# A change to a kernel

A Trainium2 kernel in Tile for eight cores. Each change is traced through the code before it is run; then its result is given, and at the end why.

## The inputs

From the reference program:

~~~python
D_MODEL = 1024
BATCH = 1
SEQ = 2048
DEPTH = 1
CHUNK = 64
D_MIX = D_MODEL
GLA_W = D_MIX // 2
GLA_HEADS = 4
GLA_DV = GLA_W // GLA_HEADS
GLA_DK = GLA_DV // 2
GLA_QK_W = GLA_HEADS * GLA_DK
GLA_GATE_RANK = 16
GLA_GATE_TAU = 16.0
HGRN_W = D_MIX // 4
HGRN_HEADS = 4
HGRN_DV = HGRN_W // HGRN_HEADS
HGRN_DK = 64
HGRN_QK_W = HGRN_HEADS * HGRN_DK
SB_W = D_MIX - GLA_W - HGRN_W
SB_HEADS = 4
SB_DH = SB_W // SB_HEADS
SB_BLOCK = 128
IN_WIDTHS = (GLA_QK_W, GLA_QK_W, GLA_W, GLA_GATE_RANK, GLA_W,
             HGRN_QK_W, HGRN_QK_W, HGRN_W, HGRN_W,
             SB_W, SB_W, SB_W, SB_W)
D_IN = sum(IN_WIDTHS)
EPS = 1e-6
kernel_name = 'hybrid_gla_hgrn2_stickbreaking_adaln'
_drawn_inputs = setup_float32
def setup_float32(seed: int = 0) -> dict:
    key = jax.random.key(0)
    ks = jax.random.split(key, 12)
    f32 = jnp.float32
    x = jax.random.normal(ks[0], (BATCH, SEQ, D_MODEL), f32)
    c = jax.random.normal(ks[1], (BATCH, D_MODEL), f32)
    w_ada = jax.random.normal(ks[2], (DEPTH, D_MODEL, 3 * D_MODEL), f32) * (0.5 * D_MODEL ** -0.5)
    b_ada = 0.02 * jax.random.normal(ks[3], (DEPTH, 3 * D_MODEL), f32)
    w_in = jax.random.normal(ks[4], (DEPTH, D_MODEL, D_IN), f32) * D_MODEL ** -0.5
    w_gla_gate2 = jax.random.normal(ks[5], (DEPTH, GLA_GATE_RANK, GLA_QK_W), f32) * GLA_GATE_RANK ** -0.5
    b_gla_gate = 0.1 * jax.random.normal(ks[6], (DEPTH, GLA_QK_W), f32)
    gla_norm_w = 1.0 + 0.1 * jax.random.normal(ks[7], (DEPTH, GLA_DV), f32)
    hgrn_lb_logits = jax.random.normal(ks[8], (DEPTH, HGRN_QK_W), f32)
    hgrn_norm_w = 1.0 + 0.1 * jax.random.normal(ks[9], (DEPTH, HGRN_DV), f32)
    w_out = jax.random.normal(ks[10], (DEPTH, D_MIX, D_MODEL), f32) * D_MIX ** -0.5
    final_norm_w = 1.0 + 0.1 * jax.random.normal(ks[11], (D_MODEL,), f32)
    return {'x': x, 'c': c, 'w_ada': w_ada, 'b_ada': b_ada, 'w_in': w_in,
            'w_gla_gate2': w_gla_gate2, 'b_gla_gate': b_gla_gate, 'gla_norm_w': gla_norm_w,
            'hgrn_lb_logits': hgrn_lb_logits, 'hgrn_norm_w': hgrn_norm_w,
            'w_out': w_out, 'final_norm_w': final_norm_w}
def setup_float32(seed=0):
    import zlib
    import numpy as np
    out = dict(_drawn_inputs(seed))
    spreads = {}
    factors = {'b_ada': 3.416, 'b_gla_gate': 7.649, 'gla_norm_w': 3.642, 'hgrn_norm_w': 4.916}
    for name, (base, spread) in spreads.items():
        noise = np.random.default_rng([zlib.crc32(name.encode()), seed]).standard_normal(out[name].shape)
        drawn = base * np.exp(spread * noise) if base else spread * noise
        out[name] = __import__('jax').numpy.asarray(drawn.astype(out[name].dtype))
    for name, factor in factors.items():
        out[name] = (out[name] * factor).astype(out[name].dtype)
    return out
def setup_inputs():
    return {k: jnp.asarray(v).astype(jnp.bfloat16) for k, v in setup_float32(0).items()}
~~~

## The kernel

This version passes the check below.

~~~python
import numpy as np
import ml_dtypes
from contextlib import ExitStack
from concourse import mybir, bass
from concourse.libnrt import PhysicalAddress, get_dma_mask_from_physical, logical_to_physical_core_id
BF = mybir.dt.bfloat16
F = mybir.dt.float32
A = mybir.ActivationFunctionType
O = mybir.AluOpType
G8 = [list(range(8))]
POOL = mybir.EngineType.Pool
NB = 8
EPS = 1e-6
def input_shard_spec():
    return {}
def _target(arm, dst):
    rank = arm.logical % 8
    pd = logical_to_physical_core_id(arm.logical - rank + dst, arm.node_id_4, trn_type="TRN2")
    pa = PhysicalAddress.from_phys(pd)
    return pa, get_dma_mask_from_physical(arm.pa.phys, pd)
def pair_exchange(tc, views, tiles, ns=500):
    outs = [t[:] for t in tiles]
    with tc.collective(replica_groups=G8, shared_outs=outs, sems=2) as cc:
        cc.remote_sem_update_broadcast(cc.sems[1])
        n = len(tiles)
        for arm in tc.SwitchCoreId([POOL], n=512):
            rank = arm.logical % 8
            pa, mask = _target(arm, rank ^ 1)
            for v in views(rank):
                cc.remote_dma(v, v, remote_sem=cc.sems[0], pid=pa.pnc, routing_id=pa.rid, dma_engine_mask=mask)
        cc.wait_inc(cc.sems[0], 16 * n, acquire=outs, expected_ns=ns)
        cc.wait_inc(cc.sems[1], 16, acquire=outs)
def gather_to_zero(tc, dst):
    got = dst[:, 1:8]
    with tc.collective(replica_groups=G8, shared_outs=[got], sems=2) as cc:
        cc.remote_sem_update_broadcast(cc.sems[1])
        for arm in tc.SwitchCoreId([POOL], n=512):
            rank = arm.logical % 8
            if rank == 0:
                total = 0
                for r in range(1, 8):
                    ps = logical_to_physical_core_id(arm.logical + r, arm.node_id_4, trn_type="TRN2")
                    total += bin(get_dma_mask_from_physical(ps, arm.pa.phys)).count("1")
                cc.wait_entry_barrier(synchronizes=[got])
                cc.wait_inc(cc.sems[0], total, acquire=[got], expected_ns=4000)
            else:
                pa, mask = _target(arm, 0)
                cc.remote_dma(dst[:, rank], dst[:, 0], remote_sem=cc.sems[0], pid=pa.pnc, routing_id=pa.rid, dma_engine_mask=mask)
        cc.wait_inc(cc.sems[1], 16, acquire=[got])
def kernel(tc, ins, outs):
    nc = tc.nc
    V, S, G, T, SY = nc.vector, nc.scalar, nc.gpsimd, nc.tensor, nc.sync
    x = ins["x"][0]
    w_in = ins["w_in"][0].rearrange("(k p) n -> p k n", p=128)
    w_ada = ins["w_ada"][0].rearrange("(k p) (j n) -> p j k n", p=128, j=3)
    w_out = ins["w_out"][0]
    out = outs[0][0]
    BFN = ml_dtypes.bfloat16
    r = np.arange(128)
    notstrict = (r[None, :] >= r[:, None]).astype(np.float32)
    one, zero = np.ones_like(notstrict), np.zeros_like(notstrict)
    nmask = np.stack([np.concatenate([notstrict, one], 1), np.concatenate([zero, notstrict], 1)], 0)
    causal = (r[:, None] <= r[None, :]).astype(np.float32)
    cst_d = nc.inline_tensor(np.concatenate([np.eye(128, dtype=np.float32), causal], 1).astype(BFN), name="cst_tab")
    msk_d = nc.inline_tensor(nmask.astype(BFN), name="msk_tab")
    sc = np.where(r < 64, 1 / 16.0, 1.0).astype(np.float32)
    col_d = nc.inline_tensor(np.stack([sc, -sc, 40 / sc, -40 / sc], 1).astype(np.float32), name="col_tab")
    with ExitStack() as es:
        P1 = es.enter_context(tc.sbuf_pool(name="p1", bufs=1))
        WK = es.enter_context(tc.sbuf_pool(name="wk", bufs=2))
        PS = es.enter_context(tc.psum_pool(name="ps", bufs=1))
        pw_cm = tc.sbuf_pool(name="pw", bufs=1)
        PW = pw_cm.__enter__()
        px_cm = tc.sbuf_pool(name="px", bufs=1, side="right")
        PX = px_cm.__enter__()
        def bank(tag, dt=F, n=512, name=None, m=128):
            return PS.tile([m, n], dt, name=name or tag, tag=tag, bufs={"z": 2, "pj": 2, "wp": 1, "av": 1, "gl": 2}[tag])
        S.preload_act_table_set("natural_log_exp_and_others")
        pid = nc.partition_id()
        par = pid % 2
        head = pid // 2
        PIECES = ((0, 4), (4, 4))
        def own_rows(t, s0, ns, a):
            tk = 16 * ns
            u = 128 // tk
            v = t[s0 * 256:(s0 + ns) * 256, :].rearrange("(s a u t) d -> a s u t d", a=2, u=u, t=tk)[a]
            return v[bass.ds(pid // u, 1), bass.ds(pid % u, 1)].rearrange("s u t d -> t (s u d)")
        cT = P1.tile([128, 8], BF, name="cT")
        SY.dma_start(out=cT[:], in_=ins["c"][0].rearrange("(k p) -> p k", p=128))
        wada = PW.tile([128, 3, 8, 128], BF, name="wada")
        for j in (1, 0, 2):
            SY.dma_start(out=wada[:, j], in_=w_ada[:, j, :, bass.ds(pid * 128, 128)])
        bada = P1.tile([128, 3], BF, name="bada")
        SY.dma_start(out=bada[:], in_=ins["b_ada"][0].rearrange("(j n) -> n j", j=3)[bass.ds(pid * 128, 128), :])
        cst = P1.tile([128, 256], BF, name="cst")
        SY.dma_start(out=cst[:], in_=cst_d[:, :])
        fnw = PW.tile([1, 1024], BF, name="fnw")
        SY.dma_start(out=fnw[:], in_=ins["final_norm_w"][:].unsqueeze(0))
        ident, caus = cst[:, 0:128], cst[:, 128:256]
        xv = x.rearrange("(i q p) d -> p q i d", q=2, p=128)
        xin = [PX.tile([128, 2, 1024], BF, name=f"xin{g}") for g in range(4)]
        def ldx(g):
            SY.dma_start(out=xin[g][:], in_=xv[:, bass.ds(par, 1), 2 * g:2 * g + 2, :].rearrange("p q i d -> p (q i) d"))
        ldx(0)
        ldx(1)
        nhalf = P1.tile([128, 8], F, name="nhalf")
        G.memset(nhalf[:], -0.5)
        ones = P1.tile([128, 128], BF, name="ones")
        G.memset(ones[:], 1.0)
        bgl = P1.tile([128, 1], F, name="bgl")
        G.memset(bgl[:], 0.0)
        rstm = P1.tile([128, 1024], BF, name="rstm")
        G.memset(rstm[:], 1.0)
        G.memset(rstm[:, ::128], 0.0)
        nm = P1.tile([128, 1024], BF, name="nm")
        G.memset(nm[:, 0:768], 0.0)
        nwc = P1.tile([128, 2], BF, name="nwc")
        G.memset(nwc[:], 1.0)
        zz = P1.tile([128, 512], BF, name="zz")
        G.memset(zz[:], 0.0)
        QK = P1.tile([128, 8, 1024], BF, name="QK")
        Qi, Ki, Q64, K64, Q32, K32, Qd, Kd = [QK[:, e, :] for e in (0, 1, 2, 3, 4, 5, 6, 7)]
        G.memset(QK[:, 2:6, :].bitcast(F), 0.0)
        So = P1.tile([128, 8, 192], BF, name="So")
        G.memset(So[:].bitcast(F), 0.0)
        def rsqrt(out_, in_, scale, n, m=128):
            G.tensor_scalar(out=out_, in0=in_, scalar1=scale, scalar2=EPS, op0=O.mult, op1=O.add)
            G.tensor_tensor(out=out_, in0=out_, in1=nhalf[0:m, 0:n], op=O.pow)
        epsc = P1.tile([128, 1], F, name="epsc")
        G.memset(epsc[:], EPS)
        def rsqrt_act(ap, scale, m=128):
            S.activation(out=ap, in_=ap, func=A.Ln, scale=scale, bias=epsc[0:m])
            S.activation(out=ap, in_=ap, func=A.Exp, scale=-0.5)
        cf = P1.tile([128, 8], F, name="cf")
        V.tensor_scalar(out=cf[:], in0=cT[:], scalar1=-40.0, scalar2=None, op0=O.max)
        ce = P1.tile([128, 8], F, name="ce")
        S.activation(out=ce[:], in_=cf[:], func=A.Exp, scale=-1.0)
        S.activation(out=ce[:], in_=ce[:], func=A.Ln, bias=1.0)
        S.activation(out=ce[:], in_=ce[:], func=A.Exp, scale=-1.0)
        ca = P1.tile([128, 8], BF, name="ca")
        V.tensor_tensor(out=ca[:], in0=cf[:], in1=ce[:], op=O.mult)
        pa = bank("gl", n=4, name="pa")
        for j in (1, 0, 2):
            for k in range(8):
                T.matmul(pa[:, j:j + 1], lhsT=wada[:, j, k, :], rhs=ca[:, k:k + 1], start=(k == 0), stop=(k == 7))
        ada1 = P1.tile([128, 3], F, name="ada1")
        V.tensor_tensor(out=ada1[:], in0=pa[:, 0:3], in1=bada[:], op=O.add)
        adar = P1.tile([128, 8, 3], F, name="adar")
        with tc.collective(replica_groups=G8, shared_outs=[adar[:]], sems=1) as cc:
            cc.remote_dma_broadcast_einops(adar[:], ada1[:], remote_sem=cc.sems[0], repeat="R p f -> S p R f")
            cc.wait_inc(cc.sems[0], 16, acquire=[adar[:]])
        scl = P1.tile([128, 8], F, name="scl")
        V.tensor_scalar(out=scl[:], in0=adar[:, :, 1], scalar1=1.0, scalar2=None, op0=O.add)
        shf = P1.tile([128, 8], F, name="shf")
        V.tensor_copy(shf[:], adar[:, :, 0])
        WF = PW.tile([128, 8, 512], BF, name="WF")
        WT = P1.tile([128, 8, 512], BF, name="WT")
        wl = PW.tile([128, 8, 16], BF, name="wl")
        def hold(ap):
            V.tensor_copy(ap, scl[0:1, 0:1])
        def ldw(t, c0, base, n):
            hold(t[0:1, 0, c0:c0 + 1])
            SY.dma_start(out=t[:, :, c0:c0 + n], in_=w_in[:, :, bass.ds(head * n + base, n)])
        SY.dma_start(out=wl[:], in_=w_in[:, :, 1024:1040])
        w2 = P1.tile([16, 64], BF, name="w2")
        SY.dma_start(out=w2[:], in_=ins["w_gla_gate2"][0][:, bass.ds(head * 64, 64)])
        bgb = P1.tile([64, 1], BF, name="bgb")
        SY.dma_start(out=bgb[:], in_=ins["b_gla_gate"][0][bass.ds(head * 64, 64)].unsqueeze(1))
        ldw(WF, 128, 256, 64)
        ldw(WF, 128 + 64, 2832, 64)
        ldw(WT, 448, 3088, 64)
        hold(xin[2][0:1, 0, 0:1])
        ldx(2)
        hold(xin[3][0:1, 0, 0:1])
        ldx(3)
        ldw(WF, 448, 2576, 64)
        ldw(WF, 256 + 64, 1808, 64)
        colt = P1.tile([128, 4], F, name="colt")
        SY.dma_start(out=colt[:], in_=col_d[:, :])
        sc_p, sc_n, cl_p, cl_n = colt[:, 0:1], colt[:, 1:2], colt[:, 2:3], colt[:, 3:4]
        ldw(WF, 0, 0, 64)
        ldw(WF, 64, 1552, 64)
        ldw(WT, 0, 512, 128)
        ldw(WT, 128, 2064, 64)
        ldw(WT, 192, 1040, 128)
        ldw(WT, 320, 2320, 64)
        ldw(WT, 384, 3344, 64)
        SY.dma_start(out=nm[:, 768:1024], in_=msk_d[bass.ds(par, 1), :, :].rearrange("a p n -> p (a n)"))
        G.tensor_copy(bgl[0:64, :], bgb[:])
        Wo = P1.tile([128, 4, 2, 1024], BF, name="Wo")
        hold(Wo[0:1, 0, 0, 0:1])
        hold(Wo[0:1, 0, 1, 0:1])
        V.tensor_copy(Wo[64:65, 0, 1, 0:1], scl[64:65, 0:1])
        SY.dma_start(out=Wo[:, :, 0, :], in_=w_out[0:512, :].rearrange("(h p) n -> p h n", p=128))
        SY.dma_start(out=Wo[0:64, :, 1, :], in_=w_out[512:768, :].rearrange("(h p) n -> p h n", p=64))
        SY.dma_start(out=Wo[64:128, :, 1, :], in_=w_out[768:1024, :].rearrange("(h p) n -> p h n", p=64))
        SY.dma_start(out=nwc[:, 0:1], in_=ins["gla_norm_w"][0].unsqueeze(1))
        SY.dma_start(out=nwc[0:64, 1:2], in_=ins["hgrn_norm_w"][0].unsqueeze(1))
        xres = []
        for (s0, ns) in PIECES:
            tk = 16 * ns
            t = P1.tile([2 * tk, 1024], BF, name=f"xres{s0}")
            for a in range(2):
                V.tensor_copy(t[a * tk:a * tk + 1, 0:1], scl[a * tk:a * tk + 1, 0:1])
                SY.dma_start(out=t[a * tk:(a + 1) * tk], in_=own_rows(x, s0, ns, a))
            xres.append(t)
        nwf = P1.tile([128, 2], F, name="nwf")
        G.tensor_copy(nwf[:], nwc[:])
        ss = P1.tile([128, 8], F, name="ss")
        rs8 = P1.tile([128, 8], F, name="rs8")
        def xnorm(g):
            for i in (2 * g, 2 * g + 1):
                sq = WK.tile([128, 1024], BF, name="sq", bufs=2)
                if i % 2 == 0:
                    S.activation(out=sq[:], in_=xin[g][:, i % 2, :], func=A.Square, accum_out=ss[:, i:i + 1])
                else:
                    V.scalar_tensor_tensor(out=sq[:], in0=xin[g][:, i % 2, :], scalar=1.0, in1=xin[g][:, i % 2, :], op0=O.mult, op1=O.mult, accum_out=ss[:, i:i + 1])
            rsqrt(rs8[:, 2 * g:2 * g + 2], ss[:, 2 * g:2 * g + 2], 1.0 / 1024, 2)
            for i in (2 * g, 2 * g + 1):
                V.tensor_scalar(out=xin[g][:, i % 2, :], in0=xin[g][:, i % 2, :], scalar1=rs8[:, i:i + 1], scalar2=None, op0=O.mult)
        xnorm(0)
        xnorm(1)
        hT = P1.tile([128, 8, 1024], BF, name="hT")
        def transp(hf):
            for kk in range(4):
                pt = bank(("z", "wp", "z", "av")[kk], BF, 1024, "pt")
                for u in range(2):
                    k = 2 * kk + u
                    for i in range(4):
                        T.transpose(pt[:, u * 512 + i * 128:u * 512 + (i + 1) * 128], xin[hf * 2 + i // 2][:, i % 2, k * 128:(k + 1) * 128], ident)
                for u in range(2):
                    k = 2 * kk + u
                    src = pt[:, u * 512:u * 512 + 512]
                    if u == 0:
                        V.tensor_scalar(out=hT[:, k, hf * 512:(hf + 1) * 512], in0=src, scalar1=scl[:, k:k + 1], scalar2=shf[:, k:k + 1], op0=O.mult, op1=O.add)
                    else:
                        S.activation(out=hT[:, k, hf * 512:(hf + 1) * 512], in_=src, func=A.Identity, scale=scl[:, k:k + 1], bias=shf[:, k:k + 1])
        def projF(c0, m, o0, hf):
            pp = bank("pj", name="pp")
            for k in range(8):
                T.matmul(pp[o0:o0 + m, :], lhsT=WF[:, k, c0:c0 + m], rhs=hT[:, k, hf * 512:(hf + 1) * 512], start=(k == 0), stop=(k == 7))
            return pp
        kG = P1.tile([128, 2, 1024], BF, name="kG")
        vA = P1.tile([128, 2, 8, 64], BF, name="vA")
        ka = P1.tile([128, 1024], BF, name="ka")
        qT = P1.tile([128, 1024], BF, name="qT")
        qq = P1.tile([128, 1024], BF, name="qq")
        yg = P1.tile([128, 1024], F, name="yg")
        qbf = P1.tile([128, 1024], BF, name="qbf")
        fnb = P1.tile([128, 1024], BF, name="fnb")
        gab = P1.tile([128, 1024], BF, name="gab")
        transp(0)
        wlT = PW.tile([16, 8, 128], BF, name="wlT")
        pl = bank("gl", BF, 1024, "pl", 16)
        for k in range(8):
            T.transpose(pl[:, k * 128:(k + 1) * 128], wl[:, k, :], ident)
        V.tensor_copy(wlT[:].rearrange("p k n -> p (k n)"), pl[:])
        pg = bank("gl", name="pg")
        for k in range(8):
            T.matmul(pg[:, k * 64:(k + 1) * 64], lhsT=wlT[:, k, :], rhs=w2[:], start=True, stop=True)
        V.tensor_copy(WF[:, :, 256:320], pg[:].rearrange("p (k n) -> p k n", k=8))
        xnorm(2)
        xnorm(3)
        def f_kc(hf):
            sl = slice(hf * 512, hf * 512 + 512)
            pp = projF(128, 128, 0, hf)
            V.tensor_copy(kG[64:128, bass.ds(par, 1), sl].rearrange("p a n -> p (a n)"), pp[64:128, :])
            S.copy(ka[0:64, sl], pp[0:64, :])
        def f_qc(hf):
            sl = slice(hf * 512, hf * 512 + 512)
            pp = projF(448, 64, 64, hf)
            S.copy(qT[64:128, sl], pp[64:128, :])
        def f_gate(hf):
            sl = slice(hf * 512, hf * 512 + 512)
            pp = projF(256, 128, 0, hf)
            V.tensor_scalar(out=yg[:, sl], in0=pp[:], scalar1=bgl[:], scalar2=None, op0=O.add)
        def f_q(hf):
            sl = slice(hf * 512, hf * 512 + 512)
            pp = projF(0, 128, 0, hf)
            S.mul(qq[0:64, sl], pp[0:64, :], 0.125)
            V.tensor_scalar(out=qbf[64:128, sl], in0=pp[64:128, :], scalar1=-40.0, scalar2=None, op0=O.max)
        def t_vc(hf):
            pp = bank("pj", n=256, name="pvc")
            for e in range(4):
                i = hf * 4 + e
                for k in range(8):
                    T.matmul(pp[:, e * 64:e * 64 + 64], lhsT=hT[:, k, i * 128:(i + 1) * 128], rhs=WT[:, k, 448:512], start=(k == 0), stop=(k == 7))
            V.tensor_copy(vA[:, bass.ds(par, 1), hf * 4:hf * 4 + 4, :].rearrange("p a i n -> p (a i n)"), pp[:])
        f_kc(0)
        t_vc(0)
        f_gate(0)
        f_q(0)
        transp(1)
        f_kc(1)
        t_vc(1)
        pair_exchange(tc, lambda rk: [kG[64:128, rk % 2, :], vA[:, rk % 2]], [kG, vA], 4000)
        f_qc(0)
        f_qc(1)
        f_gate(1)
        f_q(1)
        for n in range(2):
            pb = bank("gl", name="pb")
            T.matmul(pb[:], lhsT=ones[0:1, :], rhs=fnw[:, n * 512:n * 512 + 512], start=True, stop=True)
            S.copy(fnb[:, n * 512:(n + 1) * 512], pb[:])
            pb = bank("gl", name="pb")
            for q in range(4):
                dg = WK.tile([128, 128], BF, name="dg", bufs=4)
                V.tensor_scalar(out=dg[:], in0=ident, scalar1=adar[:, n * 4 + q, 2:3], scalar2=None, op0=O.mult)
                T.matmul(pb[:, q * 128:(q + 1) * 128], lhsT=ones[:], rhs=dg[:], start=True, stop=True)
            S.copy(gab[:, n * 512:(n + 1) * 512], pb[:])
        for h in range(4):
            for f in range(2):
                V.tensor_tensor(out=Wo[:, h, f], in0=Wo[:, h, f], in1=gab[:], op=O.mult)
        px_cm.__exit__(None, None, None)
        pw_cm.__exit__(None, None, None)
        PB = es.enter_context(tc.sbuf_pool(name="pb", bufs=1, reuse_waits="tile"))
        py_cm = tc.sbuf_pool(name="py", bufs=1, side="right", reuse_waits="tile")
        PY = py_cm.__enter__()
        t1 = PY.tile([128, 1024], F, name="t1")
        ab = PY.tile([128, 1024], F, name="ab")
        S.activation(out=ab[:], in_=yg[:], func=A.Abs)
        S.activation(out=ab[:], in_=ab[:], func=A.Exp, scale=-1.0)
        S.activation(out=ab[:], in_=ab[:], func=A.Ln, bias=1.0)
        S.activation(out=t1[64:128], in_=qbf[64:128], func=A.Exp, scale=-1.0)
        S.activation(out=t1[64:128], in_=t1[64:128], func=A.Ln, bias=1.0)
        sgq = PY.tile([128, 1024], BF, name="sgq")
        lastln = S.activation(out=sgq[64:128], in_=t1[64:128], func=A.Exp, scale=-1.0)
        lf = PY.tile([128, 1024], F, name="lf")
        V.scalar_tensor_tensor(out=lf[:], in0=yg[:], scalar=0.0, in1=ab[:], op0=O.min, op1=O.subtract)
        b = PY.tile([128, 1024], F, name="b")
        V.tensor_tensor_scan(out=b[:], data0=rstm[:], data1=lf[:], initial=0.0, op0=O.mult, op1=O.add)
        kGv = kG[64:128].rearrange("p a (i n) -> p i a n", n=128)
        tv = P1.tile([128, 8, 448], BF, name="tv")
        gt = tv[:, :, 192:448]
        gs = PB.tile([128, 8, 256], BF, name="gs")
        ot = PB.tile([128, 8, 256], BF, name="ot")
        def t_tok(i):
            pp = bank("pj", name="pv")
            for k in range(8):
                T.matmul(pp[:, 0:448], lhsT=hT[:, k, i * 128:(i + 1) * 128], rhs=WT[:, k, 0:448], start=(k == 0), stop=(k == 7))
            S.copy(tv[:, i, :], pp[:, 0:448])
        for i in range(8):
            t_tok(i)
        V.tensor_tensor(out=t1[64:128], in0=lf[64:128], in1=yg[64:128], op=O.subtract)
        b5 = b[:].rearrange("p (c t) -> p c t", t=32)
        G.tensor_tensor(out=ab[:].rearrange("p (c t) -> p c t", t=32), in0=b5, in1=b5[:, :, 15:16].broadcast_to([128, 32, 32]), op=O.subtract)
        def diff(eng, dd, m):
            n = 1024 // (2 * m)
            bb = b[:].rearrange("p (c t) -> p c t", t=2 * m)
            ref = bb[:, :, m - 1:m].broadcast_to([128, n, m])
            dv = dd[:].rearrange("p (c t) -> p c t", t=2 * m)
            eng.tensor_tensor(out=dv[:, :, m:], in0=bb[:, :, m:], in1=ref, op=O.subtract)
            eng.tensor_tensor(out=dv[:, :, :m], in0=ref, in1=bb[:, :, :m], op=O.subtract)
            return dd
        d32 = diff(G, lf, 32)
        S.activation(out=ka[64:128], in_=t1[64:128], func=A.Exp)
        V.tensor_tensor(out=qq[64:128], in0=qbf[64:128], in1=sgq[64:128], op=O.mult)
        dec = P1.tile([128, 2, 8], F, name="dec")
        def ddt():
            return WK.tile([128, 1024], F, name="dd", tag="dd", bufs=2)
        def ebt():
            return WK.tile([128, 1024], BF, name="eb", bufs=2)
        S.activation(out=dec[:, bass.ds(par, 1), :].rearrange("p a n -> p (a n)"), in_=b[:, 127::128], func=A.Exp, scale=sc_p)
        b3 = b[:].rearrange("p (c t) -> p c t", t=128)
        dd = ddt()
        V.tensor_tensor(out=dd[:].rearrange("p (c t) -> p c t", t=128), in0=b3[:, :, 127:128].broadcast_to([128, 8, 128]), in1=b3, op=O.subtract)
        eb = ebt()
        S.activation(out=eb[:], in_=dd[:], func=A.Exp, scale=sc_p)
        V.tensor_tensor(out=Ki, in0=ka[:], in1=eb[:], op=O.mult)
        kv = P1.tile([128, 2, 8, 128], BF, name="kv")
        for hf in range(2):
            pt = bank("gl", BF, 512, "ptk")
            for e in range(4):
                i = hf * 4 + e
                T.transpose(pt[:, e * 128:(e + 1) * 128], Ki[:, i * 128:(i + 1) * 128], ident)
            kt = WK.tile([128, 4, 128], BF, name="kt")
            V.tensor_copy(kt[:].rearrange("p e n -> p (e n)"), pt[:])
            pk = bank("pj", name="pk")
            for e in range(4):
                i = hf * 4 + e
                T.matmul(pk[0:64, e * 128:(e + 1) * 128], lhsT=kt[:, e, 0:64], rhs=tv[:, i, 0:128], start=True, stop=True)
                T.matmul(pk[64:128, e * 128:(e + 1) * 128], lhsT=kt[:, e, 64:128], rhs=tv[:, i, 128:256], start=True, stop=True)
            V.tensor_copy(kv[:, bass.ds(par, 1), hf * 4:hf * 4 + 4, :].rearrange("p a i n -> p (a i n)"), pk[:])
        pair_exchange(tc, lambda rk: [kv[:, rk % 2], dec[:, rk % 2]], [kv, dec])
        eb = ebt()
        S.activation(out=eb[:], in_=b[:], func=A.Exp, scale=sc_p)
        V.tensor_tensor(out=Qi, in0=qq[:], in1=eb[:], op=O.mult)
        def level(m, dd, Q, K):
            eb = ebt()
            S.activation(out=eb[:], in_=dd[:], func=A.Exp, scale=sc_p)
            ev = eb[:].rearrange("p (c t) -> p c t", t=2 * m)
            def vw(t):
                return t.rearrange("p (c t) -> p c t", t=2 * m)
            V.tensor_tensor(out=vw(Q)[:, :, m:], in0=vw(qq[:])[:, :, m:], in1=ev[:, :, m:], op=O.mult)
            V.tensor_tensor(out=vw(K)[:, :, :m], in0=vw(ka[:])[:, :, :m], in1=ev[:, :, :m], op=O.mult)
        level(64, diff(V, ddt(), 64), Q64, K64)
        level(32, d32, Q32, K32)
        dd = ab
        V.tensor_scalar(out=dd[:], in0=dd[:], scalar1=cl_p, scalar2=cl_n, op0=O.min, op1=O.max)
        eb = ebt()
        S.activation(out=eb[:], in_=dd[:], func=A.Exp, scale=sc_p)
        V.tensor_tensor(out=Qd, in0=qq[:], in1=eb[:], op=O.mult)
        eb = ebt()
        lastexp = S.activation(out=eb[:], in_=dd[:], func=A.Exp, scale=sc_n)
        lastg = V.tensor_tensor(out=Kd, in0=ka[:], in1=eb[:], op=O.mult)
        py_cm.__exit__(None, None, None)
        def gla(u, i0):
            ps = bank("gl", name="pst")
            rw = slice(u * 64, u * 64 + 64)
            T.matmul(ps[:], lhsT=zz[rw, 0:128], rhs=zz[rw, :], start=True, stop=True, skip_group_check=True)
            for e in range(4):
                c0 = (i0 + e) * 128
                pe = ps[:, e * 128:(e + 1) * 128]
                T.matmul(pe, lhsT=K64[rw, c0:c0 + 128], rhs=Q64[rw, c0:c0 + 128], start=False, stop=False, skip_group_check=True)
                for q in range(2):
                    d = c0 + q * 64
                    T.matmul(pe[q * 64:q * 64 + 64, q * 64:q * 64 + 64], lhsT=K32[rw, d:d + 64], rhs=Q32[rw, d:d + 64], start=False, stop=False, skip_group_check=True)
                for q in range(4):
                    d = c0 + q * 32
                    T.matmul(pe[q * 32:q * 32 + 32, q * 32:q * 32 + 32], lhsT=Kd[rw, d:d + 32], rhs=Qd[rw, d:d + 32], start=False, stop=(q == 3), skip_group_check=True, tile_position=(u * 64, q * 32))
            sT = PB.tile([128, 4, 128], BF, name=f"sT{u}_{i0}")
            V.tensor_tensor(out=sT[:], in0=ps[:].rearrange("p (e n) -> p e n", e=4), in1=caus.unsqueeze(1).broadcast_to([128, 4, 128]), op=O.mult)
            return sT
        rr = []
        def zrow(i):
            n = (2 * i + 2) * 128
            t = PB.tile([128, n + 4], F, name=f"rr{i}")
            G.memset(t[:, n:n + 1], 1.0)
            for lo in range(0, n, 512):
                w_ = min(512, n - lo)
                z = bank(("z", "pj")[(lo // 512) % 2], name="z")
                T.matmul(z[:, 0:w_], lhsT=qT[64:128, i * 128:i * 128 + 128], rhs=kGv[:, lo // 256:(lo + w_) // 256], start=True, stop=True)
                with tc.issue_after(lastexp.ins):
                    o = S.activation(out=t[:, lo:lo + w_], in_=z[:, 0:w_], func=A.Sigmoid, scale=-0.125)
            rr.append(t)
            return o
        def sb(i):
            n = (2 * i + 2) * 128
            cuts = [0, n] if n <= 1024 else [0, (n // 512) * 256, n]
            av = bank("av", n=64)
            left = 2 * i + 2
            t = rr[i]
            for c in range(len(cuts) - 2, -1, -1):
                lo, hi = cuts[c], cuts[c + 1]
                m = hi - lo
                if hi == n:
                    mk = nm[:, 1024 - m:1024][:, ::-1]
                else:
                    mk = nm[:, 0:1].broadcast_to([128, m])
                V.tensor_tensor_scan(out=t[:, lo:hi][:, ::-1], data0=t[:, lo:hi][:, ::-1], data1=mk, initial=t[:, hi:hi + 1], op0=O.mult, op1=O.max)
                w = PB.tile([128, 1024], BF, name="w", bufs=3)
                G.tensor_tensor(out=w[:, 0:m], in0=t[:, lo + 1:hi + 1], in1=t[:, lo:hi], op=O.subtract)
                wp = bank("wp" if i < 4 or c else "z", BF, 1024, name="wp")
                for o in range(0, m, 128):
                    T.transpose(wp[:, o:o + 128], w[:, o:o + 128], ident)
                wT = PB.tile([128, 1024], BF, name="wT", bufs=3)
                S.copy(wT[:, 0:m], wp[:, 0:m])
                for o in range(0, m, 128):
                    j = (lo + o) // 128
                    T.matmul(av[:], lhsT=wT[:, o:o + 128], rhs=vA[:, j % 2, j // 2, :], start=(left == 2 * i + 2), stop=(left == 1))
                    left -= 1
            S.copy(ot[:, i, 192:256], av[:])
        PG = es.enter_context(tc.sbuf_pool(name="pg", bufs=1, side="right", reuse_waits="tile"))
        Sf = PG.tile([128, 16, 128], F, name="Sf")
        G.memset(Sf[:, 0, :], 0.0)
        def gla_out(i0):
            po = bank("gl", name="po")[:].rearrange("p (a n) -> p a n", a=2)
            T.matmul(po.rearrange("p a n -> p (a n)"), lhsT=zz[0:1, 0:128], rhs=zz[0:1, :], start=True, stop=True, skip_group_check=True)
            s2 = WK.tile([128, 4], F, name="s2")
            for e in range(2):
                i = i0 + e
                T.matmul(po[:, e, 0:192], lhsT=Qi[:, i * 128:i * 128 + 128], rhs=So[:, i, :], start=False, stop=False, skip_group_check=True)
                T.matmul(po[:, e, 0:128], lhsT=scores[0, i // 4][:, i % 4, :], rhs=tv[:, i, 0:128], start=False, stop=True, skip_group_check=True)
                T.matmul(po[:, e, 128:192], lhsT=scores[1, i // 4][:, i % 4, :], rhs=tv[:, i, 128:192], start=False, stop=True, skip_group_check=True)
                jk = WK.tile([128, 128], BF, name="jk")
                S.activation(out=jk[:], in_=po[:, e, 0:128], func=A.Square, accum_out=s2[:, 2 * e:2 * e + 1])
                S.activation(out=jk[:, 0:64], in_=po[:, e, 128:192], func=A.Square, scale=float(2.0 ** 0.5), accum_out=s2[:, 2 * e + 1:2 * e + 2])
            rsqrt_act(s2[:], 1.0 / 128)
            for e in range(2):
                i = i0 + e
                V.scalar_tensor_tensor(out=ot[:, i, 0:128], in0=po[:, e, 0:128], scalar=s2[:, 2 * e:2 * e + 1], in1=gs[:, i, 0:128], op0=O.mult, op1=O.mult)
                V.scalar_tensor_tensor(out=ot[:, i, 128:192], in0=po[:, e, 128:192], scalar=s2[:, 2 * e + 1:2 * e + 2], in1=gs[:, i, 128:192], op0=O.mult, op1=O.mult)
        def states(c0, c1, hh):
            for c in range(c0, c1):
                V.scalar_tensor_tensor(out=Sf[:, c + 1, :], in0=Sf[:, c, :], scalar=dec[:, c % 2, c // 2:c // 2 + 1], in1=kv[:, c % 2, c // 2, :], op0=O.mult, op1=O.add)
            sfv = Sf[:].rearrange("p (i a) n -> p a i n", a=2)[:, bass.ds(par, 1)].rearrange("p a i n -> p (a i) n")
            s4 = slice(hh * 4, hh * 4 + 4)
            if 1:
                S.copy(So[0:64, s4, 0:128], sfv[0:64, s4])
                S.copy(So[64:128, s4, 128:192], sfv[64:128, s4, 0:64])
        def spread(p):
            s0, ns = PIECES[p]
            tk = 16 * ns
            OT = PG.tile([128, 2, ns, 128], BF, name=f"OT{p}")
            for i in range(ns):
                pt = bank("gl", BF, 256, "pto")
                for f in range(2):
                    T.transpose(pt[:, f * 128:f * 128 + 128], ot[:, s0 + i, f * 128:f * 128 + 128], ident)
                for f in range(2):
                    S.activation(out=OT[:, f, i, :], in_=pt[:, f * 128:f * 128 + 128], func=A.Copy, scale=nwf[:, f:f + 1])
            OR = PG.tile([128, 2, 8, tk], BF, name=f"OR{p}")
            with tc.collective(replica_groups=G8, shared_outs=[OR[:]], sems=1) as cc:
                for f in range(2):
                    cc.remote_dma_broadcast_einops(OR[:, f], OT[:, f].rearrange("p i (u t) -> p (i u) t", t=tk), remote_sem=cc.sems[0], rearrange="R p S f -> S p R f")
                cc.wait_inc(cc.sems[0], 32, acquire=[OR[:]], expected_ns=2500)
            return OR
        def finish(p, OR):
            s0, ns = PIECES[p]
            tk = 16 * ns
            m = 2 * tk
            res = WK.tile([m, 1024], F, name="res", tag="dd", bufs=2)
            for n in range(2):
                py = bank("pj", name="py", m=m)
                for h in range(4):
                    for f in range(2):
                        T.matmul(py[:], lhsT=OR[:, f, 2 * h:2 * h + 2, :].rearrange("p a t -> p (a t)"), rhs=Wo[:, h, f, n * 512:n * 512 + 512], start=(h + f == 0), stop=(h == 3 and f == 1))
                V.tensor_tensor(out=res[:, n * 512:n * 512 + 512], in0=py[:], in1=xres[p][:, n * 512:n * 512 + 512], op=O.add)
            sq = WK.tile([m, 1024], BF, name="sqo", tag="sq", bufs=2)
            rs = WK.tile([m, 1], F, name="rs")
            S.activation(out=sq[:], in_=res[:], func=A.Square, accum_out=rs[:])
            rsqrt_act(rs[:], 1.0 / 1024, m)
            gat = hT if p == 0 else QK
            V.scalar_tensor_tensor(out=gat[:, 0, :], in0=res[:], scalar=rs[:], in1=fnb[0:m], op0=O.mult, op1=O.mult)
            return gat
        def gather(p, gat):
            s0, ns = PIECES[p]
            tk = 16 * ns
            gather_to_zero(tc, gat)
            u = 128 // tk
            ov = out[s0 * 256:(s0 + ns) * 256, :].rearrange("(s a u t) d -> a s t u d", a=2, u=u, t=tk)
            for a in range(2):
                for sl in range(ns):
                    SY.dma_start(out=ov[a, sl], in_=gat[a * tk:(a + 1) * tk, sl * u:(sl + 1) * u, :])
        def sbgate(i0):
            V.tensor_tensor(out=ot[:, i0:i0 + 4, 192:256], in0=ot[:, i0:i0 + 4, 192:256], in1=gs[:, i0:i0 + 4, 192:256], op=O.mult)
        def sbgate(i0):
            V.tensor_tensor(out=ot[:, i0:i0 + 4, 192:256], in0=ot[:, i0:i0 + 4, 192:256], in1=gs[:, i0:i0 + 4, 192:256], op=O.mult)
        for i in range(4):
            zrow(i)
        scores = {(u, g): gla(u, 4 * g) for g in range(2) for u in range(2)}
        sb(0)
        zrow(4)
        sb(1)
        zrow(5)
        sb(2)
        zrow(6)
        burst = zrow(7)
        with tc.issue_after(burst.ins):
            burst = S.activation(out=gs[:], in_=gt, func=A.Sigmoid)
        with tc.issue_after(burst.ins):
            S.preload_act_table_set("natural_log_exp_and_others")
        V.tensor_tensor(out=gs[:], in0=gt, in1=gs[:], op=O.mult)
        sb(3)
        states(0, 7, 0)
        sb(4)
        with tc.issue_after(burst.ins):
            gla_out(0)
            gla_out(2)
        sb(5)
        sbgate(0)
        OR0 = spread(0)
        sb(6)
        states(7, 15, 1)
        with tc.issue_after(burst.ins):
            gla_out(4)
        sb(7)
        with tc.issue_after(burst.ins):
            gla_out(6)
        sbgate(4)
        with tc.issue_after(burst.ins):
            g0 = finish(0, OR0)
            OR1 = spread(1)
            gather(0, g0)
            g1 = finish(1, OR1)
            gather(1, g1)
~~~

## The check

Each version is built for the chip and then run in the instruction-level simulator with its race detector on. The run must end, and the outputs must be finite and agree with the reference within bounds. A version can fail by a data race, a semaphore race, a deadlock, NaN or inf, wrong values, a read of memory that it has not written, or a refusal by the build. The simulator fills memory that was never written with NaN and refuses most reads of bytes that still belong to an earlier tile. Tile gives a tile its slot at its first write; tiles of one tag take their slots in the order in which the code first writes them, while other ready work may be reordered; a deadlock over slots is found when the kernel is built.

## Change 1, to the kernel above

~~~diff
--- before.py
+++ after.py
@@ -480,14 +480,12 @@
                 i = i0 + e
                 V.scalar_tensor_tensor(out=ot[:, i, 0:128], in0=po[:, e, 0:128], scalar=s2[:, 2 * e:2 * e + 1], in1=gs[:, i, 0:128], op0=O.mult, op1=O.mult)
                 V.scalar_tensor_tensor(out=ot[:, i, 128:192], in0=po[:, e, 128:192], scalar=s2[:, 2 * e + 1:2 * e + 2], in1=gs[:, i, 128:192], op0=O.mult, op1=O.mult)
-        def states(c0, c1, hh):
+        def states(c0, c1):
             for c in range(c0, c1):
-                V.scalar_tensor_tensor(out=Sf[:, c + 1, :], in0=Sf[:, c, :], scalar=dec[:, c % 2, c // 2:c // 2 + 1], in1=kv[:, c % 2, c // 2, :], op0=O.mult, op1=O.add)
+                G.scalar_tensor_tensor(out=Sf[:, c + 1, :], in0=Sf[:, c, :], scalar=dec[:, c % 2, c // 2:c // 2 + 1], in1=kv[:, c % 2, c // 2, :], op0=O.mult, op1=O.add)
             sfv = Sf[:].rearrange("p (i a) n -> p a i n", a=2)[:, bass.ds(par, 1)].rearrange("p a i n -> p (a i) n")
-            s4 = slice(hh * 4, hh * 4 + 4)
-            if 1:
-                S.copy(So[0:64, s4, 0:128], sfv[0:64, s4])
-                S.copy(So[64:128, s4, 128:192], sfv[64:128, s4, 0:64])
+            S.copy(So[0:64, :, 0:128], sfv[0:64])
+            S.copy(So[64:128, :, 128:192], sfv[64:128, :, 0:64])
         def spread(p):
             s0, ns = PIECES[p]
             tk = 16 * ns
@@ -537,13 +535,15 @@
             V.tensor_tensor(out=ot[:, i0:i0 + 4, 192:256], in0=ot[:, i0:i0 + 4, 192:256], in1=gs[:, i0:i0 + 4, 192:256], op=O.mult)
         for i in range(4):
             zrow(i)
-        scores = {(u, g): gla(u, 4 * g) for g in range(2) for u in range(2)}
+        scores = {(0, 0): gla(0, 0)}
+        zrow(4)
+        states(0, 15)
         sb(0)
-        zrow(4)
+        zrow(5)
         sb(1)
-        zrow(5)
+        zrow(6)
         sb(2)
-        zrow(6)
+        scores[1, 0] = gla(1, 0)
         burst = zrow(7)
         with tc.issue_after(burst.ins):
             burst = S.activation(out=gs[:], in_=gt, func=A.Sigmoid)
@@ -551,8 +551,9 @@
             S.preload_act_table_set("natural_log_exp_and_others")
         V.tensor_tensor(out=gs[:], in0=gt, in1=gs[:], op=O.mult)
         sb(3)
-        states(0, 7, 0)
+        scores[0, 1] = gla(0, 4)
         sb(4)
+        scores[1, 1] = gla(1, 4)
         with tc.issue_after(burst.ins):
             gla_out(0)
             gla_out(2)
@@ -560,7 +561,6 @@
         sbgate(0)
         OR0 = spread(0)
         sb(6)
-        states(7, 15, 1)
         with tc.issue_after(burst.ins):
             gla_out(4)
         sb(7)
~~~

### Trace

1. The diff, hunk by hunk.
 - `states` loses `hh`. The recurrence moves from `V.scalar_tensor_tensor` to `G.scalar_tensor_tensor`, touching `Sf`, `dec` and `kv`. The two `S.copy` calls now cover all eight entries of `So` instead of four.
 - The schedule hunk replaces the `scores` comprehension with `{(0, 0): gla(0, 0)}`, puts `zrow(4)` and `states(0, 15)` before `sb(0)`, and moves `zrow(5)`, `zrow(6)` and `gla(1, 0)` (tags z, pj, gl).
 - `states(0, 7, 0)` goes. `gla(0, 4)` comes before `sb(4)` and `gla(1, 4)` after it.
 - `states(7, 15, 1)` goes from behind `sb(6)`.

2. Does the new loop cover the old two? Before, c ran over 0..6 and then 7..14; now it runs 0..14. Trip c=0 reads `Sf[:, 0, :]`, `dec[:, 0, 0:1]` and `kv[:, 0, 0, :]`, and writes `Sf[:, 1, :]`. Trip c=7 reads `Sf[:, 7, :]`, `dec[:, 1, 3:4]` and `kv[:, 1, 3, :]`, and writes `Sf[:, 8, :]`. Trip c=14 reads `kv[:, 0, 7, :]` and writes `Sf[:, 15, :]`. Slot 0 comes from `G.memset(Sf[:, 0, :], 0.0)`. All 16 slots are written before the copies, so no NaN arises here.

3. Shapes of the copies. `sfv` takes one parity of `p (i a) n`, giving [128, 8, 128]; entry i is `Sf` slot 2i+par. At par=1, i=7 this is slot 15, which trip 14 wrote. `So[0:64, :, 0:128]` is [64, 8, 128], matching `sfv[0:64]`; `So[64:128, :, 128:192]` is [64, 8, 64], matching `sfv[64:128, :, 0:64]`. The other quadrants keep the zeros of `G.memset(So[:].bitcast(F), 0.0)`. The values match the old ones.

4. Is the operand set legal on GpSimd? `Sf`, `dec` and `kv` are all SBUF tiles (`PG`, `P1`, `P1`) in fp32, so the rule in the Trainium skill page on PSUM that GpSimd cannot touch PSUM is met. The scalar is a [128, 1] fp32 column. Operators are mult and add, and every operand starts at partition 0. The kernel already issues two-input `G.tensor_tensor` and two-op `G.tensor_scalar`. The Trainium skill does not say whether the fused three-operand form exists on this engine; no printed line refuses it. This remains a residual doubt over the build.

5. Is the chain on GpSimd ordered? Each trip reads what the previous one wrote. The GPSIMD page of the Trainium skill warns that consecutive Pool instructions are no barrier between the eight cores when one reads partitions that a different core wrote. Here every operand covers partitions 0..127 at the same positions, so core k reads only partitions 16k..16k+15, which it wrote itself. Tile also tracks the RAW on `Sf` and emits the wait it needs. No `tile_critical` disables this. The chain is ordered.

6. Are `kv` and `dec` complete at the new, earlier call? Writers are `V.tensor_copy(kv[:, bass.ds(par, 1), ...])`, the `S.activation` into `dec`, and the partner's remote DMA. `pair_exchange(tc, ..., [kv, dec])` stands earlier in the code, with `cc.wait_inc(cc.sems[0], 16 * n, acquire=outs` and n=2, so 32. Reading either parity after it depends on the acquire. Moving the call up does not pass this line.

7. Can the Pool queue close a cycle? `states` needs the exchange, which needs the partner's send. Each core's send depends on `pk`, `Ki` and the tables, all ahead of the sigmoid phase. `zrow`'s `G.memset` of `rr` columns uses tiles with names of their own in a one-buffer pool. The `w` subtractions of `sb(0)` may queue behind the 15 trips, but those trips need nothing from `sb`. The edges run one way.

8. `Sf` lies in `PG`, on the side where `PY` was closed. Its slot may overlie `t1`, `ab` and others. The first write is the same `memset` as before, on GpSimd, and it takes the reuse waits on the tile. Trips 0..14 follow on the same engine and read slot 0 in trip 0, then form a chain, so every write comes after those waits. Last readers such as `lastexp` on `ab` are in front of it.

9. ACT order. The two `S.copy` calls now come between `zrow(4)` and `zrow(5)`. The ScalarE page of the Trainium skill puts copy in every table set, so they fit beside Sigmoid whichever set is active. They wait on the chain of GpSimd; `zrow(5)` sigmoids may wait behind them, which costs time only. `burst` is still taken from `zrow(7)` and then the `gs` sigmoid; nothing before it depends on `gla_out`.

10. PSUM tag `gl`, two slots. First-write order is now `gla(0,0)`, `gla(1,0)`, `gla(0,4)`, `gla(1,4)`, then `po` twice, then `pto`. Each `ps` is released by the single `V.tensor_tensor` into `sT`. That read needs only matmuls and `caus`. The third allocation waits on the first's reader, which precedes it. `gla_out(0)` and `gla_out(2)` come after all four, and their releases need `scores[*, 0]`, `So`, `tv` and `gs`, none of them needing a later `gl` slot. No cycle.

11. Tags z, pj, wp. `zrow(4)` has n=1280, with pieces z, pj, z; `zrow(7)` has n=2048, with z, pj, z, pj. Each slot frees after its sigmoid, which depends on `lastexp` alone. `sb(0)`..`sb(3)` use `wp`; `sb(4)` has i=4, n=1280, cuts [0, 512, 1280], and takes `wp` for c=1 and z for c=0, still after `zrow(7)`. `av` is drained by each `S.copy`. `finish` takes pj at the end as before. No waiting loop.

12. Keys of `scores`. `gla_out(0)` and `gla_out(2)` use (0,0) and (1,0), both set before `sb(3)`. `gla_out(4)` and `gla_out(6)` use (0,1) and (1,1), set around `sb(4)`. `gla` calls (0,4) and (1,4) produce i0=4, matching g=1. The four `sT` names are distinct, so no buffer is overwritten.

13. Late readers of `QK`. `finish(1)` writes `QK[:, 0]`, and the gather fills `QK[:, 1:8]` on rank 0. The moved `gla` calls read slots 2..7 but still precede it in code, with dependency tracking for local writers. Likely closed.

14. Weighing: data, indices, slots and waits all hold. The riskiest new access is the GpSimd recurrence on `Sf`, closed by same-partition operands and tracked RAW. The remaining doubt is the operation's acceptance on that engine. The forecast is a pass.

Verdict before the run: it passes the check (chance of passing: 83 in 100).

### Result

The version was refused by the build.

~~~text
ValueError: I-2917: Engine Pool is invalid for TensorScalarPtr instruction. Must be DVE. A scalar_tensor_tensor runs only on the Vector engine (DVE), and the compiler refuses the program. Use nc.vector.scalar_tensor_tensor
~~~

## Trying a fix

The message refuses the Pool engine for the TensorScalarPtr instruction, the form into which `scalar_tensor_tensor` is built, and says that it must be DVE. The change set this off by rewriting `V.scalar_tensor_tensor` in `states` as `G.scalar_tensor_tensor`; all other calls of that operation are on `V`. Trip c needs `Sf[:, c, :]` times a [128, 1] column of `dec`, plus `kv[:, c % 2, c // 2, :]`. A repair has to supply the same product and sum on GpSimd in an accepted form. Going back to `V` would also build, but would give up the move. A `G.tensor_scalar` with a pointer column may meet the same refusal, since its printed Pool uses have immediates. Two `G.tensor_tensor` calls need no pointer scalar, and the kernel already gives that call a broadcast operand.

~~~diff
--- before.py
+++ after.py
@@ -483,5 +483,6 @@
         def states(c0, c1):
             for c in range(c0, c1):
-                G.scalar_tensor_tensor(out=Sf[:, c + 1, :], in0=Sf[:, c, :], scalar=dec[:, c % 2, c // 2:c // 2 + 1], in1=kv[:, c % 2, c // 2, :], op0=O.mult, op1=O.add)
+                G.tensor_tensor(out=Sf[:, c + 1, :], in0=Sf[:, c, :], in1=dec[:, c % 2, c // 2:c // 2 + 1].broadcast_to([128, 128]), op=O.mult)
+                G.tensor_tensor(out=Sf[:, c + 1, :], in0=Sf[:, c + 1, :], in1=kv[:, c % 2, c // 2, :], op=O.add)
             sfv = Sf[:].rearrange("p (i a) n -> p a i n", a=2)[:, bass.ds(par, 1)].rearrange("p a i n -> p (a i) n")
             S.copy(So[0:64, :, 0:128], sfv[0:64])
~~~

Both calls have the form that the kernel already issues on GpSimd: fp32 SBUF operands, a broadcast column and, as in `rsqrt`, an output that is also `in0`. The product and the sum stay fp32, and no tile is added. The 15 trips become 30 instructions, each reading only its own partitions, with the dependencies tracked. The risk left is a fault in the moved schedule that the refusal hid; the slot orders of `gl`, `z` and `pj` show no cycle, so a pass is likely. Chance of passing: 87 in 100.

The patched version passed the check.

The pass confirms that two `G.tensor_tensor` calls per trip are accepted and give values within bounds, with the move to GpSimd and the new schedule kept; the patched version was not run on a chip. The patch cures the fault and gives up only the single fused instruction. The forecast's "fp32 SBUF operands" is false for `kv`, which is a `BF` tile. `V` was not tried.

## Why change 1 failed

The rule that decides comes from the message: `scalar_tensor_tensor` is accepted only on the Vector engine. Operands, slots and order play no part, and any one of the 15 trips of `states(0, 15)` is enough for the refusal. Before the change the same recurrence stood under `V.`, and that engine choice was its whole protection.

On a chip. The build refuses this version, so no program exists and nothing reaches a chip.

The trace in hindsight. Step 4 went wrong. It asked the right question, then wrote "no printed line refuses it" and left "a residual doubt over the build", which step 14 outweighed with a pass. It took support from neighbours such as "two-input `G.tensor_tensor` and two-op `G.tensor_scalar`". Those are other instructions and vouch for nothing about the fused one.

The printed code gave a hint: the passing kernel has six `scalar_tensor_tensor` call sites, in `xnorm`, `lf`, `states`, twice in `gla_out` and in `finish`, and all are on `V`. That is a hint and no proof; the rule itself is in the message.

Step 4 also puts `Sf`, `dec` and `kv` "in fp32", which is false for `kv`: it is `P1.tile([128, 2, 8, 128], BF, name="kv")`. The refusal does not turn on that dtype, and the patched version passes with `kv` as it is.

In step 11, "depends on `lastexp` alone" is false, since a sigmoid also needs its `z` matmul. The pass shows no second fault behind the refusal, so the forecast failed on the engine's acceptance of the instruction and not on the moved schedule.

To carry over. When a change swaps the engine prefix of an instruction, check that this exact instruction is accepted on the new engine. Legal operands and legal use of `tensor_scalar` and `tensor_tensor` on `nc.gpsimd` do not show that `scalar_tensor_tensor` is.
